# A change to a kernel

A Trainium2 kernel in raw Bass. Each change is traced through the code before it is run; then its result is given, and at the end why.

## The inputs

From the reference program:

~~~python
D_MODEL = 1024
BATCH = 1
SEQ = 256
DEPTH = 1
ATTN_HEADS = 8
ATTN_HEAD_DIM = 64
ATTN_WIDTH = ATTN_HEADS * ATTN_HEAD_DIM
KV_RANK = 256
IDX_HEADS = 8
IDX_DIM = 64
TOPK_MAX = 256
ATTN_QBLOCK = 64
N_BUCKETS = 32
MAX_DISTANCE = 128
SSM_HEADS = 16
SSM_HEAD_DIM = 64
SSM_INNER = SSM_HEADS * SSM_HEAD_DIM
SSM_GROUPS = 2
SSM_STATE = 128
CONV_WIDTH = 4
CONV_CH = SSM_INNER + 2 * SSM_GROUPS * SSM_STATE
SSD_CHUNK = 128
N_EXPERTS = 32
TOP_K = 4
D_EXPERT = D_MODEL
SWIGLU_LIMIT = 7.0
SWIGLU_ALPHA = 1.702
MOE_BLOCK = 128
EPS = 1e-6
SPLIT_SIZES = (ATTN_WIDTH, KV_RANK, IDX_HEADS * IDX_DIM, IDX_DIM, IDX_HEADS, SSM_INNER, CONV_CH, SSM_HEADS, 2 * D_MODEL)
D_IN = sum(SPLIT_SIZES)
DEPTH_2 = 2
D_MIX = D_MODEL
ATTN_WIDTH_2 = D_MIX // 2
ATTN_HEADS_2 = ATTN_WIDTH_2 // ATTN_HEAD_DIM
DILATED_PATTERNS = ((128, 1), (512, 4), (2048, 16))
ROPE_THETA = 10000.0
MLSTM_WIDTH = D_MIX - ATTN_WIDTH_2
MLSTM_HEADS = 4
MLSTM_HEAD_DIM = MLSTM_WIDTH // MLSTM_HEADS
def setup_inputs(seed=0):
    out = dict(first_inputs(seed))
    for name, value in second_inputs(seed + 1).items():
        if name != "x":
            out[name + "_2"] = value
    return out
def setup_inputs(seed=0):
    import zlib
    import numpy as np
    out = dict(_drawn_inputs(seed))
    spreads = {}
    factors = {'kv_norm': 3.515,
     'q_norm': 8.0,
     'k_norm': 7.725,
     'idx_k_ln_w': 4.987,
     'idx_k_ln_b': 6.881,
     'd_skip': 11.408,
     'b_gu': 5.946,
     'b_dn': 5.345,
     'mlstm_conv_b_2': 3.071,
     'ffn_post_g_2': 3.568,
     'conv_b': 4.06,
     'b_router': 3.035,
     'mlstm_head_g_2': 2.694}
    for name, (base, spread) in spreads.items():
        noise = np.random.default_rng([zlib.crc32(name.encode()), seed]).standard_normal(out[name].shape)
        drawn = base * np.exp(spread * noise) if base else spread * noise
        out[name] = __import__('jax').numpy.asarray(drawn.astype(out[name].dtype))
    for name, factor in factors.items():
        out[name] = (out[name] * factor).astype(out[name].dtype)
    return out
~~~

## The kernel

This version passes the check below. Parts that the changes do not touch are left out, as marked.

~~~python
from contextlib import ExitStack
import math
import numpy as np
import concourse.bass as bass
from concourse import mybir
F32 = mybir.dt.float32
I32 = mybir.dt.int32
ACT = mybir.ActivationFunctionType
ALU = mybir.AluOpType
AX = mybir.AxisListType
P = 128
D = 1024
L = 256
KC = D // P
NT = L // P
# ... lines 16 to 18 left out
BUCKETS, MAX_DIST = 32, 128
# ... lines 20 to 28 left out
EPS = 1e-6
LAYERS = 2
MH = 4
FF = ((8 * D // 3 + 255) // 256) * 256
FC = FF // P
SLOT = 4096
SLOTS = 4
MOE_SLOTS = 6
# ... lines 37 to 39 left out
C_Q, C_KV, C_QI, C_KI = 0, 512, 768, 1280
C_Z, C_XBC, C_DT, C_GATE = 1352, 2376, 3912, 3928
# ... lines 42 to 44 left out
        self.at, self.n = {}, 0
# ... lines 46 to 51 left out
CONSTS = Layout([("ident", P), ("tri_le", P), ("tri_ge", P), ("ones", 2 * P), ("ssd_mask", P), ("causal", NT * L),
# ... lines 53 to 57 left out
PARAMS2 = Layout([("mix_pre", KC), ("mix_post", KC), ("ffn_pre", KC), ("ffn_post", KC), ("conv_w", 8 * 5),
                  ("conv_b", 8), ("head_g", MH), ("ffn_w", 2 * FC * 3), ("ffn_b", 2 * FC), ("gate_b", 16)])
def constants():
# ... lines 61 to 87 left out
    bucket = np.where(n < exact, n, np.minimum(large, BUCKETS - 1))
# ... lines 89 to 92 left out
class Uses:
# ... lines 94 to 98 left out
        self.at = {}
# ... lines 100 to 113 left out
    def ready(self, *name, it=0):
        b = self.at[name][0]
        return self.full[b], it * (self.fills_per[b] * self.inc) + (self.base[b] + self.filled[name]) * self.inc
    def released(self, *name, it=0):
        return self.free[self.at[name][0]], self._value(name, it) + 1
    def fills(self, *name):
        return self.full[self.at[name][0]], self.inc
    def frees(self, *name):
        return self.free[self.at[name][0]], 1
    def after(self, passes=1):
        return [b + passes * p for b, p in zip(self.base, self.per)]
class Steps:
    def __init__(self, eng, sem):
        self.eng, self.sem, self.n = eng, sem, 0
# ... lines 128 to 130 left out
        self.eng.wait_ge(self.sem, self.n)
    def restart(self):
# ... lines 133 to 139 stand in the diff
    u += [("kv_up", s, t) for s in range(2) for t in range(NT)]
    u += [("dots", 0, g) for g in range(4)] + [("xbc", 2), ("xbc", 3), ("m", 6)]
    u += [("dots", 1, g) for g in range(4)] + [("kT", t) for t in range(NT)]
    u += [("xbc", 4), ("xbc", 5), ("dt",), ("m", 7)]
    for t in range(NT):
        u += [("S", t, g) for g in range(4)] + [("z", t, 0), ("z", t, 1), ("m", 8 + t)]
        u += [("PT", t, j) for j in range(2 * (t + 1))] + [("O", t)]
    u += [("ga", 0), ("ga", 1), ("m", 10), ("ga", 2), ("ga", 3), ("m", 11)]
    u += [("xT", t, j) for t in range(NT) for j in range(2)] + [("BT",), ("acum",)]
# ... lines 149 to 155 left out
    u += [("x1", p) for p in range(4)] + [("ss", 2)]
# ... lines 157 to 159 left out
def front_slots():
    s = [("ada", j) for j in range(4)]
    s += [("win", 0), ("win", 1), ("ada", 4), ("win", 2), ("ada", 5), ("win", 3), ("ada", 6), ("wkv",), ("win", 4)]
    s += [("ada", 7), ("win", 5), ("win", 6), ("ada", 8), ("win", 7), ("ada", 9), ("gate", 0), ("ada", 10)]
# ... lines 164 to 171 left out
def layer_banks():
    u = [("ss", 0)]
    u += [("gates",)] + [("mqk", p) for p in range(4)] + [("aq", t) for t in range(NT)] + [("bc",)]
    u += [("ak", t) for t in range(NT)] + [("r", 0, d) for d in range(2)]
    u += [("qk", c) for c in range(2)] + [("kt", t) for t in range(NT)] + [("mv", t) for t in range(NT)]
# ... lines 177 to 185 stand in the diff
    u += [("down", c) for c in range(KC)] + [("ss", 3)]
    return u
LAYER_SLOTS = [("win", j) for j in (3, 4, 0, 1, 5, 2, 6)] + [("wout", j) for j in range(2)] + \
              [("up", j) for j in range(11)] + [("down", c, h) for c in range(4) for h in range(2)]
assert len(PAIR_SLOTS) % MOE_SLOTS == 0 and len(LAYER_SLOTS) % SLOTS == 0
# ... lines 191 to 193 left out
def lay_out(i):
# ... lines 195 to 205 left out
    params2 = np.stack([np.concatenate(
# ... lines 207 to 218 left out
INPUTS = ["xT", "consts", "params", "params2", "w_ada", "w_in", "w_kv_up", "w_attn_o", "w_ssm_o", "w_out", "w_router",
          "w_gu", "b_gu", "w_dn", "b_dn", "w_in_2", "w_out_2", "w_up_2", "w_down_2"]
class Arena:
    def __init__(self, ap, at=0):
        self.ap, self.at = ap, at
    def take(self, *dims):
        n = int(np.prod(dims))
        assert self.at + n <= self.ap.shape[1], (self.at, n, self.ap.shape)
        v = self.ap[:, self.at:self.at + n]
        self.at += n
        if len(dims) == 2:
            v = v.rearrange("p (a b) -> p a b", a=dims[0])
        if len(dims) == 3:
            v = v.rearrange("p (a b c) -> p a b c", a=dims[0], b=dims[1])
        return v
def matmul(pe, out, lhsT, rhs, first=True, last=True, **kw):
    return pe.matmul(out, lhsT, rhs, start=first, stop=last, **kw)
# ... lines 236 to 239 left out
class Memory:
    def __init__(self, nc, ctx):
        sb = lambda name, n: ctx.enter_context(nc.sbuf_tensor(name, [P, n], F32))
        self.ring = sb("ring", SLOTS * SLOT)
        self.xT = sb("residual", KC * L)[:, :].rearrange("p (k t) -> p k t", k=KC)
        self.h = sb("normed", KC * L)[:, :].rearrange("p (k t) -> p k t", k=KC)
        self.consts, self.params = sb("consts_sb", CONSTS.n), sb("params_sb", PARAMS.n)
        self.mod, self.small, self.route = sb("mod_sb", 48), sb("small", 1024), sb("route", 512)
        self.flag = ctx.enter_context(nc.sbuf_tensor("flag", [P, 1], I32))
        self.work = sb("work", WORK)
        self.psum = ctx.enter_context(nc.psum_tensor("psum", [P, BANKS, 512], F32))
    def K(self, name, rows=P):
        return CONSTS.of(self.consts, name, rows)
    def prm(self, name, rows=P):
        return PARAMS.of(self.params, name, rows)
    def slot(self, i, *dims):
        n = int(np.prod(dims))
        ring, at = (self.ring, i * SLOT) if i < SLOTS else (self.work, WORK - (MOE_SLOTS - i) * SLOT)
        v = ring[:, at:at + n]
        return v.rearrange("p (a b) -> p a b", a=dims[0])
WORK = 26800
PAIRS_OF_HEADS = (0, 1, 4, 5)
class Experts:
    def __init__(self, mem, sem, tag):
# ... lines 264 to 272 left out
        self.step = sem("experts_step" + tag)
        self.mem = mem
# ... lines 275 to 278 left out
        A = Arena(mem.work)
# ... lines 280 to 288 left out
    def load_weights(self, sp, io, S, B, slot, p, it=None):
        first = it is None
        it = 0 if first else it
        before = lambda *name: (B.ready(*name, it=it)[0], B.ready(*name, it=it)[1] - B.per[B.no(name)])
        used = [before("u", 1), (self.down_half, it), before("dn", 1), B.ready("g", 0, it=it), B.ready("u", 0, it=it),
                B.ready("g", 1, it=it)]
        for i, name in enumerate(PAIR_SLOTS):
            kind, half, e = name
            if e == 0 and not (first and i < MOE_SLOTS):
                sp.wait_ge(*used[i // 2])
# ... lines 299 to 305 left out
            sp.dma_start(dst, src.rearrange("a (k p) n -> p (a k) n", p=P)).then_inc(*S.fills(*name))
    def load_biases(self, pool, io, B, p, it):
        full, n = B.ready("u", 1, it=it)
        pool.wait_ge(full, n - B.per[B.no(("u", 1))])
        pool.dma_start(self.b_gu[0:2, :], io["b_gu"][bass.ds(2 * p, 2), :]).then_inc(self.bias_in, 16)
    def more_rounds(self, eng):
        return eng.value_load(self.flag[0:1, 0:1], min_val=0, max_val=1) > 0
    def pick(self, dve, e2, B=None, it=0):
# ... lines 314 to 325 left out
        it = 0 if isinstance(it, int) and it < 0 else it
# ... lines 327 to 334 left out
    def take_gathered(self, act, B, psum, it=0):
# ... lines 336 to 340 left out
        act.nop().then_inc(self.rows_ready, 1)
# ... lines 342 to 389 left out
    def act_part(self, act, B, psum, it):
        for half in range(2):
            act.wait_ge(self.clipped, it * 2 + half + 1)
            act.activation(self.u[:, half], self.g[:, half], ACT.Sigmoid, scale=ALPHA).then_inc(self.sig_ready, 1)
# ... lines 394 to 413 left out
    def glu(self, dve, B, psum, it):
        for half in range(2):
# ... lines 416 to 419 left out
            dve.nop().then_inc(self.clipped, 1)
# ... lines 421 to 436 left out
def first_block(nc, ctx, io, mem):
    sem = lambda n: ctx.enter_context(nc.semaphore(n))
    xT, h, psum, mod = mem.xT, mem.h, mem.psum, mem.mod
    K, prm, slot = mem.K, mem.prm, mem.slot
# ... lines 441 to 444 left out
    B = Uses(bank_full, bank_free, front_banks())
    S = Uses(slot_full[0:SLOTS], slot_full[0:SLOTS], front_slots(), inc=16)
    BP = Uses(bank_full, bank_free, PAIR_BANKS, base=B.after())
    SP = Uses(slot_full, slot_full, PAIR_SLOTS, inc=16, base=S.after() + [0] * (MOE_SLOTS - SLOTS))
    params_in = sem("params_in_1")
    small_in = sem("small_in")
# ... lines 451 to 456 left out
    sq_ready = sem("sq_ready")
    var_ready = sem("var_ready")
    rstd_ready = sem("rstd_ready")
    scaled_ready = sem("scaled_ready")
    h_ready = sem("h_ready")
# ... lines 462 to 474 left out
    A = Arena(mem.work)
# ... lines 476 to 478 left out
    sig = A.take(2 * KC, L)
# ... lines 480 to 483 left out
    at = A.at
# ... lines 485 to 506 left out
    mixed = z.rearrange("p t n -> p (t n)").rearrange("p (k n) -> p k n", k=KC)
    line_sb = attnT.rearrange("p a b -> p (a b)")[0:HEADS, 0:384]
    SM = Arena(mem.small)
    cond, st, rs = SM.take(KC), SM.take(64), SM.take(64)
    a1, a2 = SM.take(KC), SM.take(KC)
# ... lines 512 to 516 left out
    rstd = SM.take(L)
    ident, ones = K("ident"), K("ones")[:, 0:P]
# ... lines 519 to 522 left out
    def _(sp):
        sp.dma_start(mem.params[:, :], io["params"]).then_inc(params_in, 16)
# ... lines 525 to 533 left out
        def load(src, *name):
            if order.index(name) >= SLOTS:
                sp.wait_ge(*slot_used(order[order.index(name) - SLOTS]))
            k, n = src.shape[0] // P, src.shape[1]
            sp.dma_start(slot(S.no(name), k, n), kpm(src)).then_inc(*S.fills(*name))
        win = [(C_Q, 512), (C_KV, 512), (C_QI + 256, 328)] + [(C_XBC + 512 * j, 512) for j in range(3)] + \
              [(C_Z + 512 * j, 512) for j in range(2)]
        for name in front_slots():
            kind, j = name[0], name[-1]
            if kind == "ada":
                load(io["w_ada"][:, 512 * j:512 * j + 512], *name)
                if j == 0:
                    sp.dma_start(xT, io["xT"]).then_inc(small_in, 16)
                    sp.dma_start(mem.consts[:, :], io["consts"]).then_inc(small_in, 16)
                if j == 3:
                    sp.dma_start(w_dt, kpm(io["w_in"][:, C_DT:C_DT + SH])).then_inc(narrow_in, 16)
                    sp.dma_start(w_r, kpm(io["w_router"])).then_inc(narrow_in, 16)
# ... lines 551 to 562 left out
        sp.wait_ge(*slot_used(("wout", 1)))
        sp.wait_ge(mixed_ready, 1)
# ... lines 565 to 573 left out
        step = Steps(pool, pool_step)
# ... lines 575 to 589 left out
    def _(pe):
        pe.wait_ge(params_in, 16)
        pe.wait_ge(small_in, 32)
        def bank(*name):
            return psum[:, B.no(name)]
        def sum_mod(j):
            pe.wait_ge(ada_sum, j + 1)
            pe.wait_ge(*B.empty("m", j))
            for i in range(4):
                ins = matmul(pe, bank("m", j)[:, i:i + 1], acc[:, j % 3, i * P:(i + 1) * P], ones[:, 0:1])
            ins.then_inc(*B.fills("m", j))
        def sum_squares(n, sq):
            pe.wait_ge(sq_ready, n)
            pe.wait_ge(*B.empty("ss", n))
            for k in range(KC):
                ins = matmul(pe, bank("ss", n)[:, 0:L], ones, sq[:, k], k == 0, k == KC - 1)
            ins.then_inc(*B.fills("ss", n))
# ... lines 607 to 614 left out
        def by_feature(name, w, c0, rhs=h, kc=KC):
            pe.wait_ge(*B.empty(*name))
            for i in range(2):
                for k in range(kc):
                    ins = matmul(pe, bank(*name)[:, i * L:(i + 1) * L], w[:, k, c0 + i * P:c0 + (i + 1) * P], rhs[:, k],
                                 k == 0, k == kc - 1)
            ins.then_inc(*B.fills(*name))
# ... lines 622 to 624 left out
        def transposes(name, blocks):
            pe.wait_ge(*B.empty(*name))
# ... lines 627 to 635 stand in the diff
        by_token(("kv",), w, 0, 256)
        by_feature(("qi", 0), w, 256)
        pe.wait_ge(*S.ready("win", 2))
        w = slot(S.no(("win", 2)), KC, 328)
        by_feature(("qi", 1), w, 0)
        by_token(("kw",), w, 256, 72)
        pe.wait_ge(*B.empty("bvec"))
        matmul(pe, bank("bvec")[0:HEADS, 0:384], prm("rel_bias", BUCKETS), K("bucket", BUCKETS)).then_inc(*B.fills("bvec"))
        sum_mod(4)
        def conv_inputs(j):
            w = wait_slot("win", 3 + j)
            by_feature(("xbc", 2 * j), w, 0)
            by_feature(("xbc", 2 * j + 1), w, 256)
        def pair_of_heads(t, name, q, keys, n):
            for g, h0 in enumerate(PAIRS_OF_HEADS):
                pe.wait_ge(*B.empty(name, t, g))
                for i in range(2):
                    hd = h0 + 2 * i
                    rr = slice(64 * (hd % 2), 64 * (hd % 2) + 64)
# ... lines 655 to 686 left out
        for t in range(NT):
            nk = (t + 1) * P
            pair_of_heads(t, "S", qT, lambda rr, hd, nk=nk: kT[rr, hd // 2, 0:nk], nk)
            by_token(("z", t), wait_slot("win", 6 + t), 0, 512)
# ... lines 691 to 695 left out
            pe.wait_ge(*B.empty("O", t))
            pe.wait_ge(*B.released("PT", t, 2 * t + 1))
# ... lines 698 to 702 left out
            ins.then_inc(*B.fills("O", t))
# ... lines 704 to 762 left out
        pe.wait_ge(*B.released("O", 1))
# ... lines 764 to 781 left out
        pe.wait_ge(h_ready, 2 * KC)
# ... lines 783 to 796 left out
        matmul(pe, bank("cum")[:, 2 * E:3 * E], ones, X.mask[:, 1], False, True).then_inc(*B.fills("cum"))
# ... lines 798 to 819 left out
    def _(act):
        step = Steps(act, act_step)
        act.wait_ge(params_in, 16)
        step(act.activation(ea, prm("a_log"), ACT.Exp))
        act.activation(cond, prm("c"), ACT.Silu).then_inc(cond_ready, 1)
        act.wait_ge(small_in, 32)
        act.activation(sig[:, 0:KC], xT, ACT.Square).then_inc(sq_ready, 1)
        def take(out, in_, *name, func=ACT.Copy, **kw):
            act.wait_ge(*B.ready(*name))
            act.activation(out, in_, func, **kw).then_inc(*B.frees(*name))
        def bank(*name):
            return psum[:, B.no(name)]
        def two(v, n=2):
            return v.rearrange("p (a b) -> p a b", a=n)
        def root(n, out, in_):
            act.wait_ge(var_ready, n)
            act.activation(out, in_, ACT.Sqrt).then_inc(rstd_ready, 1)
        root(1, rstd, rstd)
        act.wait_ge(mod_ready, 1)
        for k in range(KC):
            act.wait_ge(scaled_ready, k + 1)
            act.activation(h[:, k], h[:, k], ACT.Identity, bias=mod[:, k:k + 1]).then_inc(h_ready, 1)
# ... lines 842 to 874 left out
        step(act.activation(dt, dt, ACT.Exp, scale=-1.0))
# ... lines 876 to 922 left out
        act.activation(sig[:, 0:KC], xT, ACT.Square).then_inc(sq_ready, 1)
        root(6, rstd, rstd)
        act.wait_ge(mod_ready, 2)
        for k in range(KC):
            act.wait_ge(scaled_ready, KC + k + 1)
            act.activation(h[:, k], h[:, k], ACT.Identity, bias=mod[:, 24 + k:25 + k]).then_inc(h_ready, 1)
        act.dma_start(X.b_dn[0:E, :], io["b_dn"]).then_inc(bdn_in, 16)
# ... lines 930 to 947 left out
    def _(dve):
        step = Steps(dve, dve_step)
        TS, TT, STT = dve.tensor_scalar, dve.tensor_tensor, dve.scalar_tensor_tensor
        def bank(*name):
            return psum[:, B.no(name)]
        def two(v, n=2):
            return v.rearrange("p (a b) -> p a b", a=n)
        def take(ins, *name):
            ins.then_inc(*B.frees(*name))
            dve.wait_ge(*B.released(*name))
        def signal(ins, sem, n):
            ins.then_inc(sem, 1)
            dve.wait_ge(sem, n)
        def take_mod(j):
            dve.wait_ge(*B.ready("m", j))
            take(TT(mod[:, 4 * j:4 * j + 4], bank("m", j)[:, 0:4], prm("b_ada")[:, 4 * j:4 * j + 4], ALU.add), "m", j)
        def inverse(ap, count):
            step(TS(ap, ap, 1.0 / count, EPS, ALU.mult, ALU.add))
        def product(j):
# ... lines 967 to 970 left out
            step(TS(a, w[:, 0], cond[:, 0:1], None, ALU.mult))
            for k in range(1, KC):
                ins = STT(out=a, in0=w[:, k], scalar=cond[:, k:k + 1], in1=a, op0=ALU.mult, op1=ALU.add)
# ... lines 974 to 1001 stand in the diff
            step(TT(tmp[:, 0], q_tok[:, t], q_tok[:, t], ALU.mult))
# ... lines 1003 to 1008 left out
        for t in range(NT):
            dve.wait_ge(*B.released("kw", t))
            step(dve.tensor_reduce(cnt[:, t:t + 1], kw[:, t, 0:64], AX.X, ALU.add))
            step(TS(cnt[:, t:t + 1], cnt[:, t:t + 1], -1.0 / 64, None, ALU.mult))
            step(TS(ki2[:, t, 0:64], kw[:, t, 0:64], cnt[:, t:t + 1], None, ALU.add))
            step(TT(tmp[:, 0, 0:64], ki2[:, t, 0:64], ki2[:, t, 0:64], ALU.mult))
            step(dve.tensor_reduce(st[:, 18 + t:19 + t], tmp[:, 0, 0:64], AX.X, ALU.add))
            step(TS(wi[:, t], kw[:, t, 64:72], HEADS ** -0.5 * HD ** -0.5, None, ALU.mult))
# ... lines 1017 to 1023 left out
        dve.nop().then_inc(line_ready, 1)
        take_mod(4)
        dve.wait_ge(rstd_ready, 2)
# ... lines 1027 to 1031 left out
        dve.nop().then_inc(tok_ready, 1)
# ... lines 1033 to 1048 left out
        dve.wait_ge(rstd_ready, 3)
        for t in range(NT):
            step(TT(two(k_tok[:, t], 8), two(k_tok[:, t], 8), rows(rs[:, 20 + 8 * t:28 + 8 * t], HD), ALU.mult))
        dve.nop().then_inc(tok_ready, 1)
# ... lines 1053 to 1058 left out
            step(dve.tensor_tensor_scan(rank, K("ones")[:, 0:n], eq, 0.0, ALU.mult, ALU.add))
# ... lines 1060 to 1094 left out
        signal(STT(out=dt, in0=dtv, scalar=-1.0, in1=dtv, op0=ALU.mult, op1=ALU.max), dt_abs, 1)
# ... lines 1096 to 1139 left out
        for t in range(NT):
            dve.wait_ge(*B.released("xT", t, 1))
# ... lines 1142 to 1145 left out
        for c in range(NT):
            for j in range(4):
# ... lines 1148 to 1157 left out
                dve.nop().then_inc(seg_ready, 1)
# ... lines 1159 to 1179 left out
        for c in range(NT):
            dve.wait_ge(rstd_ready, 4 + c)
            signal(TT(two(y_tok[:, c]), two(y_tok[:, c]), rows(rs[:, 2 * c:2 * c + 2], 512), ALU.mult), y_ready, c + 1)
        for p in range(4):
            dve.wait_ge(*B.ready("ya", p))
            take(TT(mixed[:, 2 * p:2 * p + 2], two(bank("ya", p)), sig[:, 2 * p:2 * p + 2], ALU.mult), "ya", p)
        for p in range(4):
            dve.wait_ge(*B.ready("ys", p))
            v = seg[:, 4 * p:4 * p + 4].rearrange("p a b -> p (a b)")
            take(TT(two(v), two(bank("ys", p)), sig[:, KC + 2 * p:KC + 2 * p + 2], ALU.mult), "ys", p)
            m = mixed[:, 2 * p:2 * p + 2]
            step(TT(m, m, two(v), ALU.add))
        dve.nop().then_inc(mixed_ready, 1)
        scale_columns(a2, prm("norm_ffn"), 32)
        dve.nop().then_inc(mod_ready, 1)
        for p in range(4):
            dve.wait_ge(*B.ready("x1", p))
            for i in range(2):
                k = 2 * p + i
                ins = STT(out=xT[:, k], in0=bank("x1", p)[:, i * L:(i + 1) * L], scalar=mod[:, 16 + k:17 + k], in1=xT[:, k],
                          op0=ALU.mult, op1=ALU.add)
                if i == 0:
# ... lines 1202 to 1208 stand in the diff
            step(dve.max(m8[:, t], X.lr[:, t]))
            pick_top(X.lr[:, t], E, TOP_K, m8[:, t], X.mask[:, t], X.tm[:, t], X.rank[:, t], cnt[:, t:t + 1])
            step(TS(X.ex[:, t], X.lr[:, t], m8[:, t, 0:1], None, ALU.subtract))
        dve.nop().then_inc(mask_ready, 1)
        dve.nop().then_inc(route_ready, 1)
# ... lines 1214 to 1216 left out
        step(dve.reciprocal(cnt[:, 2:4], cnt[:, 2:4]))
        signal(TT(X.gate[:, :, 0:E], X.ex, rows(cnt[:, 2:4], E), ALU.mult), gates_ready, 1)
        dve.wait_ge(*B.ready("cum"))
        step(TT(X.tm, two(bank("cum")[:, 0:2 * E]), X.mask, ALU.mult))
        step(TS(X.place[:, :, 0:E], X.tm, -1.0, None, ALU.add))
        take(dve.tensor_reduce(cnt[:, 4:5], bank("cum")[:, 2 * E:3 * E], AX.X, ALU.max), "cum")
        step(TS(X.flag, cnt[:, 4:5], float(CAP), None, ALU.is_gt))
        step(TS(X.place[:, :, E:], X.place[:, :, 0:2], float(-CAP), None, ALU.add))
# ... lines 1225 to 1231 left out
        with dve.If(X.more_rounds(dve)):
            with dve.Fori(1, ROUNDS) as r:
                dve.wait_ge(X.picked, r * PAIRS + 1)
                TS(X.place, X.place, float(-CAP), None, ALU.add).then_inc(X.moved, 1)
# ... lines 1236 to 1243 left out
def second_block(nc, ctx, io, mem, out, first_sum):
    sem = lambda n: ctx.enter_context(nc.semaphore(n))
    xT, h, psum = mem.xT, mem.h, mem.psum
# ... lines 1247 to 1249 left out
    slot_full = [sem(f"slot_full_2_{b}") for b in range(SLOTS)]
    B = Uses(bank_full, bank_free, layer_banks(), credit=1)
# ... lines 1252 to 1257 stand in the diff
    sq_ready, var_ready, rstd_ready = sem("sq_ready_2"), sem("var_ready_2"), sem("rstd_ready_2")
    h_ready = sem("h_ready_2")
# ... lines 1260 to 1268 left out
        sem(n) for n in ("tap_ready", "tap_used", "conv2_ready", "gelu_ready", "hid_ready"))
    out_done = sem("out_done")
    prm = lambda name: PARAMS2.of(mem.route, name)
    ident, ones = K("ident"), K("ones")[:, 0:P]
    A = Arena(mem.work)
# ... lines 1274 to 1277 left out
    mixed = Arena(mem.work, mixed_at).take(KC, L)
    w_g = A.take(KC, 16)
    rstd = A.take(1, L)[:, 0]
    cat = A.take(KC, L)
    hid_at = A.at
    av = A.take(NT, AW)
    qT, kT = A.take(4, L), A.take(4, L)
    lg_at = A.at
# ... lines 1286 to 1288 left out
    mo = A.take(MH, L)
# ... lines 1290 to 1294 left out
    st, tot = A.take(8, P + 1), A.take(8, P + 1)
    hm = A.take(NT, MH, P)
    rope_tmp = Arena(mem.work, lg_at).take(4, 8, 32)
    sq = Arena(mem.work, lg_at).take(KC, L)
# ... lines 1299 to 1304 stand in the diff
    mxr, md, inter, mt, mst, mnew, den, gn = (SM.take(8) for _ in range(8))
    ex3 = SM.take(3, 8)
# ... lines 1307 to 1310 left out
    def _(sp):
        with sp.Fori(0, LAYERS) as l:
            def used(name, j):
                kind = name[0]
                if kind == "win":
                    last = (("aq", 1), ("ak", 1), ("av", 1), ("mqk", 1), ("mqk", 3), ("mv", 1), ("mo", 1))[name[1]]
                    return B.ready(*last, it=l)
                if kind == "wout":
                    return B.ready("mix", 2 * name[1] + 1, it=l)
# ... lines 1320 to 1322 left out
            for i, name in enumerate(LAYER_SLOTS):
                kind, j = name[0], name[1]
                if i == 0:
                    sp.wait_ge(down_used[0], l * 4 + 4)
                elif i in (1, 3):
                    sp.wait_ge(down_used[1], l * 4 + 3 + i // 2)
                elif i >= SLOTS:
                    sp.wait_ge(*used(LAYER_SLOTS[i - SLOTS], i))
                lay = bass.ds(l, 1)
                if kind == "up":
                    dst = slot(S.no(name), KC, 512)
                    for part in range(2):
                        src = io["w_up_2"][lay, :, part * FF + 256 * j:part * FF + 256 * j + 256]
                        sp.dma_start(dst[:, :, part * 256:part * 256 + 256], src.rearrange("a (k p) n -> p (a k) n", p=P))\
                          .then_inc(*S.fills(*name))
                    continue
                if kind == "down":
                    half = name[2]
                    src = io["w_down_2"][lay, half * FF // 2:(half + 1) * FF // 2, 256 * j:256 * j + 256]
                    dst = slot(S.no(name), FC // 2, 256)
                else:
# ... lines 1344 to 1364 stand in the diff
                    v = aqk[:, i, t].rearrange("p (h c n) -> p h c n", h=HEADS, c=2)
                    cos = across(K("cos")[:, 32 * t:32 * t + 32], HEADS)
# ... lines 1367 to 1373 left out
                    pool.nop().then_inc(rope_ready, 1)
            step.restart()
    @block.tensor
    def _(pe):
        pe.nop().then_inc(down_used[0], 4)
        for free in bank_free:
            pe.nop().then_inc(free, 1)
        with pe.Fori(0, LAYERS) as l:
            def bank(*name):
                return psum[:, B.no(name)]
            def empty(*name):
                pe.wait_ge(*B.empty(*name, it=l))
            def ready(*name):
                pe.wait_ge(*S.ready(*name, it=l))
                return slot(S.no(name), KC, 512)
# ... lines 1389 to 1397 stand in the diff
                for t in range(NT):
                    empty(name, t)
                    for k in range(KC):
                        ins = matmul(pe, bank(name, t)[:, 0:n], h[:, k, t * P:(t + 1) * P], w[:, k, 0:n], k == 0, k == KC - 1)
                    ins.then_inc(*B.fills(name, t))
            def by_feature(name, w, c0, rhs=h):
                empty(*name)
                for i in range(2):
                    for k in range(KC):
                        ins = matmul(pe, bank(*name)[:, i * L:(i + 1) * L], w[:, k, c0 + i * P:c0 + (i + 1) * P], rhs[:, k],
                                     k == 0, k == KC - 1)
                ins.then_inc(*B.fills(*name))
            def transposes(name, blocks):
                empty(*name)
                for i, b in enumerate(blocks):
# ... lines 1413 to 1423 stand in the diff
                w = ready("win", 3 + j)
                by_feature(("mqk", 2 * j), w, 0)
                by_feature(("mqk", 2 * j + 1), w, 256)
            by_token("aq", ready("win", 0))
            pe.wait_ge(lf_ready, l + 1)
            empty("bc")
            for s in range(2):
# ... lines 1431 to 1433 left out
                ins = matmul(pe, bank("bc")[:, 16 + 8 * s:24 + 8 * s], ones, lf[:, s])
            ins.then_inc(*B.fills("bc"))
            by_token("ak", ready("win", 1))
# ... lines 1437 to 1445 left out
            def attend(t):
# ... lines 1447 to 1456 left out
                ins.then_inc(*B.fills("O", t))
# ... lines 1458 to 1485 left out
            by_token("mv", ready("win", 5))
# ... lines 1487 to 1499 left out
            by_token("av", ready("win", 2))
# ... lines 1501 to 1506 stand in the diff
                empty("ix", j)
                for i in range(2):
                    c = 2 * j + i
# ... lines 1510 to 1518 stand in the diff
                transposes(("hT", t), [hm[:, t, i] for i in range(MH)])
            evicted("hT", 1)
            evicted("O", 1)
            for p in range(4):
                if p % 2 == 0:
                    w = ready("wout", p // 2)
# ... lines 1525 to 1537 stand in the diff
            for j in range(4):
                empty("down", 2 * j)
# ... lines 1540 to 1552 left out
            sum_squares(3)
    @block.scalar
# ... lines 1555 to 1561 stand in the diff
            def take(out_, in_, *name, func=ACT.Copy, **kw_):
                act.wait_ge(*B.ready(*name, it=l))
# ... lines 1564 to 1576 stand in the diff
                take(mqk_pad[:, 2 * p:2 * p + 2, 2:L + 2], cut(bank("mqk", p), 2), "mqk", p)
            act.wait_ge(gate_abs, l + 1)
# ... lines 1579 to 1586 left out
            for c in range(NT):
                take(qk[:, c], cut(bank("qk", c), MH), "qk", c, scale=P ** -0.5)
            for t in range(NT):
                take(k_tok[:, t], cut(bank("kt", t), MH), "kt", t, scale=P ** -0.5)
# ... lines 1591 to 1594 left out
            def numerators(s):
# ... lines 1596 to 1599 left out
                for j in range(4):
                    take(tot[:, 2 * j:2 * j + 2], cut(bank("num", s, j)[:, 0:258], 2), "num", s, j)
# ... lines 1602 to 1604 left out
            def attended(t):
                for j in range(4):
                    take(pt[:, 4 * j:4 * j + 4], cut(bank("PT", t, j), 4), "PT", t, j)
                take(cat[:, 0:4, t * P:(t + 1) * P], cut(bank("O", t), 4), "O", t)
            exponentials(0)
            for t in range(NT):
                take(v_aug[:, t, :, 0:P], cut(bank("mv", t), MH), "mv", t)
            numerators(0)
            for j in range(4):
                take(st[:, 2 * j:2 * j + 2], cut(bank("st", j)[:, 0:258], 2), "st", j)
            softmax_exp(0)
            for t in range(NT):
# ... lines 1617 to 1635 stand in the diff
                if c >= 3:
                    act.wait_ge(hid_ready, l * FC + (c - 2))
                for part in range(2):
                    f = c + FC * part
                    ins = act.activation(taps[:, c % 3, part], bank("up", c)[:, part * L:(part + 1) * L], ACT.Identity,
                                         scale=prm("ffn_w")[:, 3 * f + 1:3 * f + 2], bias=prm("ffn_b")[:, f:f + 1])
# ... lines 1642 to 1650 left out
            for c in range(KC):
                take(mixed[:, c], bank("down", c)[:, 0:L], "down", c)
# ... lines 1653 to 1659 stand in the diff
    def _(dve):
# ... lines 1661 to 1670 stand in the diff
            def filled(*name):
                dve.wait_ge(*B.ready(*name, it=l))
            def take(ins, *name):
                ins.then_inc(*B.frees(*name))
                dve.wait_ge(*B.released(*name, it=l))
            def signal(ins, sem_, n):
                ins.then_inc(sem_, 1)
                dve.wait_ge(sem_, n)
            def cut(v, n):
                return v.rearrange("p (a b) -> p a b", a=n)
            def inverse_root(n, which):
                filled("ss", n)
# ... lines 1683 to 1702 stand in the diff
                    t = chunk_of(d, s)
                    c = slice(4 * d, 4 * d + 4)
                    a = 8 * d
                    step(TT(li[:, s, c], bank("gates")[:, 16 * t + a:16 * t + a + 4], prm("gate_b")[:, a:a + 4], ALU.add))
                    ins = TT(lfx[:, s, c], bank("gates")[:, 16 * t + a + 4:16 * t + a + 8], prm("gate_b")[:, a + 4:a + 8], ALU.add)
# ... lines 1708 to 1710 left out
            signal(STT(out=lf, in0=lfx, scalar=-1.0, in1=lfx, op0=ALU.mult, op1=ALU.max), gate_abs, l + 1)
            for k in range(8):
                if k % 2 == 0:
                    dve.wait_ge(*B.released("mqk", k // 2, it=l))
                cw = prm("conv_w")[:, 5 * k:5 * k + 5]
                step(TS(mqk[:, k], mqk_pad[:, k, 0:L], cw[:, 0:1], prm("conv_b")[:, k:k + 1], ALU.mult, ALU.add))
                for j in range(1, 5):
                    ins = STT(out=mqk[:, k], in0=mqk_pad[:, k, j:j + L], scalar=cw[:, j:j + 1], in1=mqk[:, k],
# ... lines 1719 to 1780 left out
            def divide(s):
# ... lines 1782 to 1803 left out
                if s == 0:
                    dve.nop().then_inc(total_ready, 1)
# ... lines 1806 to 1818 left out
            step(TS(hs, hs, 1.0 / P, EPS, ALU.mult, ALU.add))
            signal(dve.reciprocal(hs, hs), var_ready, l * 5 + 2)
            dve.wait_ge(rstd_ready, l * 5 + 2)
            signal(TT(hm8, hm8, rows(hs, P), ALU.mult), hm_ready, l + 1)
            for t in range(NT):
                filled("hT", t)
                for i in range(MH):
                    ins = STT(out=cat[:, 4 + i, t * P:(t + 1) * P], in0=bank("hT", t)[:, i * P:(i + 1) * P],
                              scalar=prm("head_g")[:, i:i + 1], in1=mo[:, i, t * P:(t + 1) * P], op0=ALU.mult, op1=ALU.mult)
                    if i < MH - 1:
                        step(ins)
                take(ins, "hT", t)
# ... lines 1831 to 1837 stand in the diff
                    f = c + FC * part
                    u, v = bank("up", c)[:, part * L:(part + 1) * L], taps[:, c % 3, part]
                    fw = prm("ffn_w")[:, 3 * f:3 * f + 3]
                    step(STT(out=v[:, 1:], in0=u[:, 0:L - 1], scalar=fw[:, 0:1], in1=v[:, 1:], op0=ALU.mult, op1=ALU.add))
                    ins = STT(out=v[:, 0:L - 1], in0=u[:, 1:], scalar=fw[:, 2:3], in1=v[:, 0:L - 1], op0=ALU.mult, op1=ALU.add)
                    if part == 0:
                        step(ins)
                take(ins, "up", c)
                dve.nop().then_inc(conv2_ready, 1)
            def hidden(c):
                dve.wait_ge(gelu_ready, l * FC + (c + 1))
                signal(TT(hid[:, c], taps[:, c % 3, 0], taps[:, c % 3, 1], ALU.mult), hid_ready, l * FC + (c + 1))
# ... lines 1850 to 1854 left out
            inverse_root(3, 5)
            add_normed(prm("ffn_post"), 3, last=True)
def program(nc, shapes):
    io = {name: nc.dram_tensor(name, shapes[name], F32, kind="ExternalInput").ap() for name in INPUTS}
    out = nc.dram_tensor("out", [P, KC, L], F32, kind="ExternalOutput").ap()
    with ExitStack() as ctx:
        mem = Memory(nc, ctx)
# ... lines 1862 to 1872 left out
~~~

## The check

Each version is built for the chip and then run in the instruction-level simulator with its race detector on. The run must end, and the outputs must be finite and agree with the reference within bounds. A version can fail by a data race, a semaphore race, a deadlock, NaN or inf, wrong values, a read of memory that it has not written, or a refusal by the build. The simulator fills memory that was never written with NaN and refuses most reads of bytes that still belong to an earlier tile. The race detector takes semaphore waits and drains, with what follows from them, as order. Queue order serves between TensorE's matmuls and transposes, except in the row-tile case below; on another engine it does not order a compute instruction's write after an earlier compute instruction's read, whatever the distance. It also counts as data races, when nothing orders them, two engines on one PSUM bank and 32-partition quadrant, reads included; two matmuls from different row tiles of one tiling mode into one bank and quadrant; and two Pool instructions in which different Q7 cores both read or both write the same 16 partitions, the cores being counted from each operand's start partition. A wait on an engine's compute instruction covers its earlier compute instructions. Most reads of SBUF or PSUM bytes last written under another tensor's name are refused, padding included.

## Change 1, to the kernel above

~~~diff
--- before.py
+++ after.py
@@ -133,7 +133,7 @@
         self.eng.sem_clear(self.sem)
         self.n = 0
 def front_banks():
-    u = [("m", j) for j in range(4)] + [("ss", 1)]
+    u = [("m", 0), ("ss", 1)] + [("m", j) for j in range(1, 4)]
     u += [("q", t) for t in range(NT)] + [("kv", t) for t in range(NT)]
     u += [("qi", p) for p in range(2)] + [("kw", t) for t in range(NT)] + [("bvec",), ("m", 4)]
     u += [("xbc", 0), ("xbc", 1), ("m", 5), ("kvT",), ("qT", 0), ("qT", 1), ("kiT",)]
@@ -177,9 +177,9 @@
     u += [(n, t) for t in range(NT) for n in ("qT", "kT")] + [("S", 0, g) for g in range(4)]
     u += [("cT", 0, d) for d in range(2)] + [("num", 0, j) for j in range(4)] + [("st", j) for j in range(4)]
     u += [("av", t) for t in range(NT)] + [("PT", 0, j) for j in range(4)] + [("O", 0)]
-    u += [("r", 1, d) for d in range(2)] + [("S", 1, g) for g in range(4)]
+    u += [("r", 1, d) for d in range(2)] + [("S", 1, g) for g in range(4)] + [("mo", 0)]
     u += [("cT", 1, d) for d in range(2)] + [("num", 1, j) for j in range(4)] + [("ix", j) for j in range(4)]
-    u += [("mo", p) for p in range(2)] + [("PT", 1, j) for j in range(4)] + [("O", 1)]
+    u += [("mo", 1)] + [("PT", 1, j) for j in range(4)] + [("O", 1)]
     u += [("hT", t) for t in range(NT)]
     u += [("mix", p) for p in range(4)] + [("ss", 1), ("ss", 2)]
     u += [("up", c) for c in range(FC)]
@@ -627,9 +627,10 @@
             for i, b in enumerate(blocks):
                 ins = pe.transpose(bank(*name)[0:b.shape[1], i * P:(i + 1) * P], b, ident)
             ins.then_inc(*B.fills(*name))
-        for j in range(4):
+        sum_mod(0)
+        sum_squares(1, sig[:, 0:KC])
+        for j in range(1, 4):
             sum_mod(j)
-        sum_squares(1, sig[:, 0:KC])
         pe.wait_ge(h_ready, KC)
         by_token(("q",), wait_slot("win", 0), 0, 512)
         w = wait_slot("win", 1)
@@ -974,28 +975,31 @@
                 if k < KC - 1:
                     step(ins)
             signal(ins, ada_sum, j + 1)
+        def inverse_root(n):
+            dve.wait_ge(*B.ready("ss", n))
+            take(TS(rstd, bank("ss", n)[:, 0:L], 1.0 / D, EPS, ALU.mult, ALU.add), "ss", n)
+            signal(dve.reciprocal(rstd, rstd), var_ready, 1 if n == 1 else 6)
+            dve.wait_ge(rstd_ready, 1 if n == 1 else 6)
         dve.wait_ge(params_in, 16)
         dve.wait_ge(cond_ready, 1)
         for j in range(4):
             product(j)
+            if j == 1:
+                dve.wait_ge(small_in, 32)
+                inverse_root(1)
             if j >= 1:
                 take_mod(j - 1)
         take_mod(3)
         def scale_columns(a, norm, base):
             step(TS(a, mod[:, base:base + KC], 1.0, None, ALU.add))
             step(TT(a, a, norm, ALU.mult))
-        def norm_input(n, a, first):
-            dve.wait_ge(*B.ready("ss", n))
-            take(TS(rstd, bank("ss", n)[:, 0:L], 1.0 / D, EPS, ALU.mult, ALU.add), "ss", n)
-            signal(dve.reciprocal(rstd, rstd), var_ready, 1 if n == 1 else 6)
-            dve.wait_ge(rstd_ready, 1 if n == 1 else 6)
+        def norm_input(a):
             for k in range(KC):
                 STT(out=h[:, k], in0=xT[:, k], scalar=a[:, k:k + 1], in1=rstd, op0=ALU.mult, op1=ALU.mult)\
                     .then_inc(scaled_ready, 1)
         scale_columns(a1, prm("norm_mix"), 8)
         dve.nop().then_inc(mod_ready, 1)
-        dve.wait_ge(small_in, 32)
-        norm_input(1, a1, 0)
+        norm_input(a1)
         product(4)
         for t in range(NT):
             dve.wait_ge(*B.released("q", t))
@@ -1202,7 +1206,8 @@
                     step(ins)
             take(ins, "x1", p)
         dve.nop().then_inc(x1_ready, 1)
-        norm_input(2, a2, 24)
+        inverse_root(2)
+        norm_input(a2)
         dve.wait_ge(*B.ready("rl"))
         take(TT(X.lr, two(bank("rl")[:, 0:2 * E]), across(prm("b_router"), NT), ALU.add), "rl")
         for t in range(NT):
@@ -1252,6 +1257,7 @@
     S = Uses(slot_full, slot_full, LAYER_SLOTS, inc=16, twice=[("up", j) for j in range(11)])
     act_step, dve_step, pool_step = sem("act_step_2"), sem("dve_step_2"), sem("pool_step_2")
     x_ready = sem("x_ready")
+    staged_in = sem("staged_in")
     params_in = sem("params_in")
     pads_ready = sem("pads_ready")
     down_used = [sem("down_used_first"), sem("down_used_second")]
@@ -1299,6 +1305,9 @@
     hid = Arena(mem.work, hid_at).take(FC, L)
     F = Arena(mem.work, hid_at + FC * L + 600)
     taps = F.take(3, 2, L)
+    staged = mem.consts[:, CONSTS.at["ssd_mask"][0]:][:, 0:LAYERS * PARAMS2.n]
+    staged_g = mem.consts[:, CONSTS.at["bucket"][0]:][:, 0:LAYERS * KC * 16]
+    assert LAYERS * PARAMS2.n <= P + NT * L and LAYERS * KC * 16 <= 384
     SM = Arena(mem.small)
     li, lf, lfx = SM.take(2, 8), SM.take(2, 8), SM.take(2, 8)
     bcum, btot, r = SM.take(2, 8), SM.take(2, 8), SM.take(2, 8)
@@ -1344,21 +1353,25 @@
                     w = io["w_in_2"] if kind == "win" else io["w_out_2"]
                     src, dst = w[lay, :, 512 * j:512 * j + 512], slot(S.no(name), KC, 512)
                 sp.dma_start(dst, src.rearrange("a (k p) n -> p (a k) n", p=P)).then_inc(*S.fills(*name))
-        sp.wait_ge(x_ready, 1 + 2 * LAYERS)
+        sp.wait_ge(x_ready, 4 + 8 * LAYERS)
         sp.dma_start(out, xT).then_inc(out_done, 16)
         sp.wait_ge(out_done, 16)
     @block.gpsimd
     def _(pool):
         step = Steps(pool, pool_step)
-        pool.wait_ge(x_ready, 1)
+        for l in range(LAYERS):
+            pool.dma_start(staged[:, l * PARAMS2.n:(l + 1) * PARAMS2.n], io["params2"][l]).then_inc(staged_in, 16)
+            pool.dma_start(staged_g[:, l * KC * 16:(l + 1) * KC * 16].rearrange("p (k n) -> p k n", k=KC),
+                           io["w_in_2"][l, :, 3584:3600].rearrange("(k p) n -> p k n", p=P)).then_inc(staged_in, 16)
+        pool.wait_ge(x_ready, 4)
         pool.memset(mqk_pad[:, :, 0:2], 0.0).then_inc(pads_ready, 1)
         pool.memset(mqk_pad[:, :, L + 2:], 0.0).then_inc(pads_ready, 1)
         pool.memset(v_aug[:, :, :, P:], 1.0).then_inc(pads_ready, 1)
         with pool.Fori(0, LAYERS) as l:
-            pool.wait_ge(x_ready, l * 2 + 1)
-            lay = bass.ds(l, 1)
-            pool.dma_start(mem.route[:, 0:PARAMS2.n], io["params2"][lay].rearrange("a p n -> p (a n)")).then_inc(params_in, 16)
-            pool.dma_start(w_g, io["w_in_2"][lay, :, 3584:3600].rearrange("a (k p) n -> p (a k) n", p=P)).then_inc(params_in, 16)
+            pool.wait_ge(x_ready, l * 8 + 4)
+            pool.wait_ge(staged_in, 32 * LAYERS)
+            pool.tensor_copy(mem.route[:, 0:PARAMS2.n], staged[:, bass.ds(l * PARAMS2.n, PARAMS2.n)]).then_inc(params_in, 1)
+            pool.tensor_copy(w_g.rearrange("p k n -> p (k n)"), staged_g[:, bass.ds(l * (KC * 16), KC * 16)]).then_inc(params_in, 1)
             for i in range(2):
                 for t in range(NT):
                     pool.wait_ge(*B.released(("aq", "ak")[i], t, it=l))
@@ -1389,9 +1402,10 @@
             def evicted(*name):
                 pe.wait_ge(*B.released(*name, it=l))
             def sum_squares(n):
-                pe.wait_ge(sq_ready, l * 4 + n + 1)
                 empty("ss", n)
                 for k in range(KC):
+                    if k % 2 == 0:
+                        pe.wait_ge(sq_ready, l * 16 + (4 * n + k // 2 + 1))
                     ins = matmul(pe, bank("ss", n)[:, 0:L], ones, sq[:, k], k == 0, k == KC - 1)
                 ins.then_inc(*B.fills("ss", n))
             def by_token(name, w, n=512):
@@ -1413,11 +1427,12 @@
                     ins = pe.transpose(bank(*name)[:, i * P:(i + 1) * P], b, ident)
                 ins.then_inc(*B.fills(*name))
             sum_squares(0)
-            pe.wait_ge(h_ready, l * 2 + 1)
-            pe.wait_ge(params_in, l * 32 + 32)
+            pe.wait_ge(params_in, l * 2 + 2)
             empty("gates")
             for t in range(NT):
                 for k in range(KC):
+                    if t == 0:
+                        pe.wait_ge(h_ready, l * (2 * KC) + (k + 1))
                     ins = matmul(pe, bank("gates")[:, t * 16:t * 16 + 16], h[:, k, t * P:(t + 1) * P], w_g[:, k], k == 0, k == KC - 1)
             ins.then_inc(*B.fills("gates"))
             for j in range(2):
@@ -1501,6 +1516,8 @@
             attend(0)
             r_rows(1)
             logits(1)
+            w_mo = ready("win", 6)
+            by_feature(("mo", 0), w_mo, 0)
             numerators(1)
             evicted("st", 3)
             for j in range(4):
@@ -1510,9 +1527,7 @@
                     t = chunk_of(c // 4, 1)
                     ins = matmul(pe, bank("ix", j)[:, i * 129:(i + 1) * 129], mqk[:, c % 4, t * P:(t + 1) * P], st[:, c])
                 ins.then_inc(*B.fills("ix", j))
-            w = ready("win", 6)
-            for p in range(2):
-                by_feature(("mo", p), w, 256 * p)
+            by_feature(("mo", 1), w_mo, 256)
             attend(1)
             pe.wait_ge(hm_ready, l + 1)
             for t in range(NT):
@@ -1525,13 +1540,14 @@
                 by_feature(("mix", p), w, 256 * (p % 2), cat)
             sum_squares(1)
             sum_squares(2)
-            pe.wait_ge(h_ready, l * 2 + 2)
             for c in range(FC):
                 if c % 2 == 0:
                     w = ready("up", c // 2)
                 empty("up", c)
                 for part in range(2):
                     for k in range(KC):
+                        if c == 0 and part == 0:
+                            pe.wait_ge(h_ready, l * (2 * KC) + (KC + k + 1))
                         c0 = 256 * part + P * (c % 2)
                         ins = matmul(pe, bank("up", c)[:, part * L:(part + 1) * L], w[:, k, c0:c0 + P], h[:, k], k == 0, k == KC - 1)
                 ins.then_inc(*B.fills("up", c))
@@ -1555,7 +1571,6 @@
     def _(act):
         step = Steps(act, act_step)
         act.nop().then_inc(down_used[1], 4)
-        act.wait_ge(x_ready, 1)
         with act.Fori(0, LAYERS) as l:
             def bank(*name):
                 return psum[:, B.no(name)]
@@ -1564,13 +1579,17 @@
                 act.activation(out_, in_, func, **kw_).then_inc(*B.frees(*name))
             def cut(v, n):
                 return v.rearrange("p (a b) -> p a b", a=n)
-            def squares(v, n):
-                act.activation(sq, v, ACT.Square).then_inc(sq_ready, 1)
+            def squares(v, p):
+                c = slice(2 * p, 2 * p + 2)
+                act.activation(sq[:, c], v[:, c], ACT.Square).then_inc(sq_ready, 1)
+            def residual_squares(n):
+                for p in range(4):
+                    act.wait_ge(x_ready, l * 8 + (4 * n + p + 1))
+                    squares(xT, p)
             def root(out_, in_, n):
                 act.wait_ge(var_ready, l * 5 + n)
                 act.activation(out_, in_, ACT.Sqrt).then_inc(rstd_ready, 1)
-            act.wait_ge(x_ready, l * 2 + 1)
-            squares(xT, 0)
+            residual_squares(0)
             root(rstd, rstd, 1)
             act.wait_ge(pads_ready, 3)
             for p in range(4):
@@ -1617,19 +1636,18 @@
                 take(av[:, t], bank("av", t), "av", t)
             attended(0)
             exponentials(1)
+            take(mo[:, 0:2], cut(bank("mo", 0), 2), "mo", 0, func=ACT.Sigmoid)
             numerators(1)
             softmax_exp(1)
-            for p in range(2):
-                take(mo[:, 2 * p:2 * p + 2], cut(bank("mo", p), 2), "mo", p, func=ACT.Sigmoid)
+            take(mo[:, 2:4], cut(bank("mo", 1), 2), "mo", 1, func=ACT.Sigmoid)
             attended(1)
             root(hs, hs, 2)
             for p in range(4):
                 take(mixed[:, 2 * p:2 * p + 2], cut(bank("mix", p), 2), "mix", p)
-            act.wait_ge(*B.released("mix", 3, it=l))
-            squares(mixed, 1)
+                act.wait_ge(*B.released("mix", p, it=l))
+                squares(mixed, p)
             root(rstd, rstd, 3)
-            act.wait_ge(x_ready, l * 2 + 2)
-            squares(xT, 2)
+            residual_squares(1)
             root(rstd, rstd, 4)
             def tap(c):
                 act.wait_ge(*B.ready("up", c, it=l))
@@ -1653,7 +1671,7 @@
                 if c % 2 == 1:
                     act.wait_ge(*B.released("down", c, it=l))
                     act.nop().then_inc(down_used[1], 1)
-            squares(mixed, 3)
+                    squares(mixed, c // 2)
             root(rstd, rstd, 5)
             step.restart()
     @block.vector
@@ -1661,10 +1679,11 @@
         step = Steps(dve, dve_step)
         TS, TT, STT = dve.tensor_scalar, dve.tensor_tensor, dve.scalar_tensor_tensor
         for k in range(KC):
-            step(STT(out=xT[:, k], in0=first_sum[:, k], scalar=mem.mod[:, 40 + k:41 + k], in1=xT[:, k],
-                     op0=ALU.mult, op1=ALU.add))
-        dve.nop().then_inc(x_ready, 1)
-        step.restart()
+            ins = STT(out=xT[:, k], in0=first_sum[:, k], scalar=mem.mod[:, 40 + k:41 + k], in1=xT[:, k],
+                      op0=ALU.mult, op1=ALU.add)
+            if k % 2 == 1:
+                ins.then_inc(x_ready, 1)
+        dve.wait_ge(x_ready, 4)
         with dve.Fori(0, LAYERS) as l:
             def bank(*name):
                 return psum[:, B.no(name)]
@@ -1683,20 +1702,23 @@
                 take(TS(rstd, bank("ss", n)[:, 0:L], 1.0 / D, EPS, ALU.mult, ALU.add), "ss", n)
                 signal(dve.reciprocal(rstd, rstd), var_ready, l * 5 + which)
                 dve.wait_ge(rstd_ready, l * 5 + which)
-            def norm_input(g, n):
+            def norm_input(g):
                 for k in range(KC):
-                    ins = STT(out=h[:, k], in0=xT[:, k], scalar=g[:, k:k + 1], in1=rstd, op0=ALU.mult, op1=ALU.mult)
-                signal(ins, h_ready, l * 2 + n)
+                    STT(out=h[:, k], in0=xT[:, k], scalar=g[:, k:k + 1], in1=rstd, op0=ALU.mult, op1=ALU.mult)\
+                        .then_inc(h_ready, 1)
             def add_normed(g, n, last=False):
                 for k in range(KC):
                     ins = STT(out=mixed[:, k], in0=mixed[:, k], scalar=g[:, k:k + 1], in1=rstd, op0=ALU.mult, op1=ALU.mult)
                 step(ins)
                 if last:
                     step.restart()
-                signal(TT(xT, xT, mixed, ALU.add), x_ready, l * 2 + n)
+                for p in range(4):
+                    x = xT[:, 2 * p:2 * p + 2]
+                    TT(x, x, mixed[:, 2 * p:2 * p + 2], ALU.add).then_inc(x_ready, 1)
+                dve.wait_ge(x_ready, l * 8 + 4 * n)
             inverse_root(0, 1)
-            dve.wait_ge(params_in, l * 32 + 32)
-            norm_input(prm("mix_pre"), 1)
+            dve.wait_ge(params_in, l * 2 + 2)
+            norm_input(prm("mix_pre"))
             filled("gates")
             for s in range(2):
                 for d in range(2):
@@ -1831,7 +1853,7 @@
             inverse_root(1, 3)
             add_normed(prm("mix_post"), 2)
             inverse_root(2, 4)
-            norm_input(prm("ffn_pre"), 2)
+            norm_input(prm("ffn_pre"))
             def outer_taps(c):
                 dve.wait_ge(tap_ready, l * FC + (c + 1))
                 for part in range(2):
~~~

### Trace

1. Hunks in order.
 - `front_banks` and the PE preamble: `ss 1` moves behind `m 0`.
 - `layer_banks`: `mo 0` moves ahead of `cT 1`, and `mo 1` stays later.
 - First-block DVE: `inverse_root` is split from `norm_input` and runs inside the `product` loop.
 - Second block: new semaphore `staged_in`, and views `staged` and `staged_g` over `mem.consts`.
 - SP's final wait becomes `4 + 8 * LAYERS`.
 - Pool: DMAs go into the staging, with `tensor_copy` per layer into `mem.route` and `w_g`.
 - PE: `sum_squares` waits on `sq_ready` per chunk pair, `h_ready` waits are per chunk, and `mo` is split.
 - ACT: the first `x_ready` wait is removed, `squares(v, p)` writes pairs of `sq`, the `mo` takes are split, and squares go inside the mix and down loops.
 - DVE: `x_ready` counts four per addition, `h_ready` counts one per chunk.

2. First-block banks. The new list gives m0, ss1, m1, m2, m3. PE issues `sum_mod(0)`, `sum_squares(1, ...)`, then `sum_mod(1..3)`, which is the same order. DVE at j=1 has issued products 0 and 1, so `ada_sum` reaches 1 and m0 can fill. Then ss1 needs `sq_ready` 1, which ACT raises after `small_in` 32. DVE then signals `var_ready` 1, and ACT's `root(1, rstd, rstd)` answers before it waits for `mod_ready`. No cycle appears. The inputs of DVE's take are ordered by `B.ready("ss", 1)`, and `rstd` comes from SM, apart from the named small buffers. Where `acc` lies is left out.

3. Second norm of the first block. `inverse_root(2)` then `norm_input(a2)` keeps the old sequence, with value 6 on `var_ready` and `rstd_ready`.

4. `x_ready` counts. The start gives 4. In layer 0, n=2 waits 8 and n=3 waits 12; in layer 1 they wait 16 and 20. SP waits 4+16=20. ACT's `residual_squares(0)` waits 1..4 at l=0 and 9..12 at l=1; `residual_squares(1)` waits 5..8 and 13..16. Each target names the pair just written, on one engine in order, so these counts agree.

5. `sq_ready` counts. Each layer makes four groups of four, 16 in all. PE waits `l*16 + 4n + k//2 + 1`: n=0 takes 1..4, n=3 takes 13..16, and layer 1 starts at 17. The values match.

6. `h_ready` counts. Each layer makes 16. The gates wait 1..8 and `up 0` waits 9..16; at l=1 they are 17..24 and 25..32. Later matmuls follow the full set. The next DVE write of `rstd` comes long after `norm_input`, behind waits on later DVE instructions such as the `step` calls, and a wait on an instruction covers the earlier ones. Closed.

7. Staging sizes. PARAMS2.n = 32+40+8+4+132+44+16 = 276, and two layers need 552 ≤ 640. `staged_g` needs 2*8*16 = 256 ≤ 384. Pool waits `staged_in` 64 from four DMAs of 16, the full total. `params_in` now gets 2 per layer, matching `l * 2 + 2`. The copies are SBUF to SBUF on Pool, which is legal. The layer-1 copy waits `x_ready` 12, after `ffn_post` was read. Whether omitted second-block lines still read the causal or bucket constants is not printed.

8. `mo`. PE order is logits(1), mo0, numerators(1), ix, mo1; ACT takes mo0 after `exponentials(1)` and before `numerators(1)`. The bank list agrees. Eight places before mo0 stands PT(0,3), evicted in `attended(0)`. Win 6 sits at index 6, slot 2, waiting on `aq 1`, and wout waits on later uses. `win 6` is released by `mo 1`, the last reader. Closed.

9. The removed initial ACT wait. ACT may now write `sq[:, 0:2]` after `x_ready` 1, while DVE still reads `first_sum[:, 2..7]`. Is `first_sum` under `sq`? Its address is left out, so this stays a possibility only.

10. The mix loop. `squares(mixed, p)` follows `B.released("mix", p)`, ordering the read of `mixed`. PE meanwhile reads `cat` and the ring. `cat` is taken before `hid_at`, and `sq` begins at `lg_at` after it, so the matmul inputs are disjoint from `sq`.

11. The down loop. `squares(mixed, c // 2)` now runs at c=1, 3, 5, 7 instead of once after the loop. What does `sq` lie on? The code sets `hid_at = A.at`, then takes `av` (2 × AW), `qT` and `kT` (4 × 256 each), then `lg_at = A.at`. AW follows ATTN_WIDTH_2 = 512, so `lg_at = hid_at + 1024 + 2048 = hid_at + 3072`. `sq` covers `hid_at + 3072` to `hid_at + 5120`. FF = 11*256 = 2816, FC = 22, so `hid` covers `hid_at` to `hid_at + 5632`. Thus `sq` lies exactly on hid chunks 12 to 19: sq[:, 0:2] is hid chunks 12 and 13. AW would have to be 1792 or more to avoid overlap.

12. Who reads hid then? PE runs `for j in range(4): empty("down", 2 * j)`, each j making two output chunks of 128 from `("down", j, h)` weights that span both halves of FF, so every j reads all 22 hid chunks. ACT at c=1 has `B.released("down", 1)`, which proves only that j=0 is finished. PE's j=1..3 matmuls still need hid 12..13. Could PE be waiting for something behind the square? Its waits are bank frees, given by earlier evictions, `hid_ready` and weight slots, of which only `("down", 3, 1)` is loaded behind the c=1 square; `sq_ready` is next awaited in `sum_squares(3)`, after the whole down loop. So nothing orders ACT's write against the reads of j=1 and j=2.

13. The later trips. At c=3 ACT overwrites hid 14..15 with j=2 and 3 outstanding, and at c=5 it overwrites 16..17 with j=3 outstanding. Only c=7 follows all of PE's reads. In the older form the single square followed all eight down evictions, which closed this. The overwritten values would also spoil downs 2..7, but the race detector sees the unordered pair first.

14. Weighing. The down-loop overlap exists on every schedule, in layer 0 already. The `first_sum` overlap of step 9 would be met earlier if its unseen address collides, and is also a data race. Counts and bank orders hold, so no deadlock is expected beforehand. The forecast is a data race between ACT's squares into `sq` and PE's reads of `hid`.

Verdict before the run: it fails with a data race (chance of passing: 4 in 100).

### Result

The version failed with a data race.

~~~text
RaceCondition: Single-core race (core 0)
READ(work) without proper synchronization with prior op WRITE(work) which is Activation instruction #417, but this READ is only synchronized with Activation instructions through #414.
Prior Instruction I-5690 : ACT Activation out=[dt.float32@work_set+10664:[[26800, 128], [1, 512]]] in=[dt.float32@work_set+3112:[[26800, 128], [1, 512]], 0, 1, 0] func=ActivationFunctionType.Square  update:S[sq_ready_2]++1
Current Instruction I-5123 :  PE Matmult out=[dt.float32@psum_set+1536:[[4096, 128], [1, 256]]] in=[dt.float32@work_set+10664:[[26800, 128], [1, 256]], dt.float32@ring_set+12544:[[16384, 128], [1, 128]]] start_tensor_calc=False stop_tensor_calc=False tile_size=(128, 128) tile_position=(0, 0) 
~~~

## Trying a fix

Steps 11 to 13 found it. Activation I-5690 squares work+3112 into work+10664, `lg_at`. `PE` I-5123 reads the same address as hid chunk 12; ring+12544 is slot 3, offset 256, and the output psum+1536 is bank 3, that of `down 2`, hence `("down", 1, 1)`. The squares need memory outside `hid`; `cat` is idle after the mix matmuls.

~~~diff
--- before.py
+++ after.py
@@ -1407,5 +1407,5 @@
                     if k % 2 == 0:
                         pe.wait_ge(sq_ready, l * 16 + (4 * n + k // 2 + 1))
-                    ins = matmul(pe, bank("ss", n)[:, 0:L], ones, sq[:, k], k == 0, k == KC - 1)
+                    ins = matmul(pe, bank("ss", n)[:, 0:L], ones, (cat if n == 3 else sq)[:, k], k == 0, k == KC - 1)
                 ins.then_inc(*B.fills("ss", n))
             def by_token(name, w, n=512):
@@ -1580,7 +1580,7 @@
             def cut(v, n):
                 return v.rearrange("p (a b) -> p a b", a=n)
-            def squares(v, p):
+            def squares(v, p, to=sq):
                 c = slice(2 * p, 2 * p + 2)
-                act.activation(sq[:, c], v[:, c], ACT.Square).then_inc(sq_ready, 1)
+                act.activation(to[:, c], v[:, c], ACT.Square).then_inc(sq_ready, 1)
             def residual_squares(n):
                 for p in range(4):
@@ -1672,5 +1672,5 @@
                     act.wait_ge(*B.released("down", c, it=l))
                     act.nop().then_inc(down_used[1], 1)
-                    squares(mixed, c // 2)
+                    squares(mixed, c // 2, cat)
             root(rstd, rstd, 5)
             step.restart()
~~~

`cat` spans 5544 to 7592, between `mixed` and `hid`, so the down matmuls never read it. ACT's waits on `mix` cover PE's earlier reads, and next-layer writes follow `ss 3`. All `sq_ready` counts stay. The risks are a left-out alias of `cat`, a second-block read of the constants under the staging, and a fault in layer 1 that the first one hid. These look smaller than the chance that the version passes. Chance of passing: 84 in 100.

The patched version passed the check.

The run confirms that with the final squares in `cat` the version passes; the patched version was not run on a chip. The patch cures the fault: the write leaves `hid`, and `sum_squares(3)` reads the new place under the same four counts per group, so no wait is added and the overlap with the down matmuls stays. "The squares need memory outside `hid`" is too strong: issuing all four after the down loop would also mend it, at the price of that overlap. The run tested no other hunk alone.

## Why change 1 failed

The rule that decides the case comes from the code and the message: a write into aliased storage needs a wait that covers the other engine's remaining reads, and no wait orders these squares after PE's later down matmuls. Before the change, `squares(mixed, 3)` stood after all eight evictions.

A chip could be harmed: the Trainium skill's architecture page calls unsynchronized concurrent access to the same memory a real hazard, and the squares can replace hidden values that PE has yet to read.

The trace in hindsight. Steps 11 and 12 decided it, and both hold for the reported pair. Step 11 inferred AW = 512, which is not printed; the addresses in the message bear it out. Step 12 rested partly on down-loop lines that are left out. Step 9's doubt about `first_sum` under `sq` is settled for the simulator, since the patched version still lacks the initial ACT wait and passed. Step 7's question whether other code still reads the constants that staging overwrites is settled the same way, because the staging is unchanged there.

To carry over. When a scratch write moves from after a loop into it, work out which buffer its storage aliases and check that the loop's remaining iterations on other engines have finished reading those bytes.
